# A change to a kernel

A Trainium2 kernel in Tile for eight cores. Each change is traced through the code before it is run; then its result is given, and at the end why.

## The inputs

From the reference program:

~~~python
D_MODEL = 2048
BATCH = 1
SEQ = 1024
DEPTH = 1
D_MIX = D_MODEL
SB_HEADS = 8
SB_HEAD_DIM = 128
SB_WIDTH = SB_HEADS * SB_HEAD_DIM
DF_HEADS = 8
DF_QK_DIM = 64
DF_V_DIM = 2 * DF_QK_DIM
DF_WIDTH = DF_HEADS * DF_V_DIM
ROPE_DIM = DF_QK_DIM // 4
ROPE_THETA = 500000.0
PLE_DIM = 256
Q_BLOCK = 128
NORM_EPS = 1e-6
SUBLN_EPS = 1e-5
LAMBDA_STD = 0.1
IN_SIZES = (SB_WIDTH, SB_WIDTH, SB_WIDTH, SB_WIDTH,
            DF_HEADS * 2 * DF_QK_DIM, DF_HEADS * 2 * DF_QK_DIM,
            DF_WIDTH, DF_WIDTH)
IN_COLS = sum(IN_SIZES)
kernel_name = "hybrid_stickbreak_diffattn_ple"
_drawn_inputs = setup_float32
def setup_float32(seed: int = 0) -> dict:
    key = jax.random.key(0)
    ks = jax.random.split(key, 16)
    f32 = jnp.float32
    nrm = lambda k, shape, scale: jax.random.normal(k, shape, f32) * scale
    return {
        "x": nrm(ks[0], (BATCH, SEQ, D_MODEL), 1.0),
        "p": nrm(ks[1], (DEPTH, BATCH, SEQ, PLE_DIM), 1.0),
        "norm_mix_g": 1.0 + nrm(ks[2], (DEPTH, D_MODEL), 0.02),
        "w_in": nrm(ks[3], (DEPTH, D_MODEL, IN_COLS), D_MODEL ** -0.5),
        "lambda_q1": nrm(ks[4], (DEPTH, DF_QK_DIM), LAMBDA_STD),
        "lambda_k1": nrm(ks[5], (DEPTH, DF_QK_DIM), LAMBDA_STD),
        "lambda_q2": nrm(ks[6], (DEPTH, DF_QK_DIM), LAMBDA_STD),
        "lambda_k2": nrm(ks[7], (DEPTH, DF_QK_DIM), LAMBDA_STD),
        "subln_g": 1.0 + nrm(ks[8], (DEPTH, DF_V_DIM), 0.02),
        "w_out": nrm(ks[9], (DEPTH, D_MIX, D_MODEL), D_MIX ** -0.5),
        "norm_ple_g": 1.0 + nrm(ks[10], (DEPTH, D_MODEL), 0.02),
        "w_ple_gate": nrm(ks[11], (DEPTH, D_MODEL, D_MODEL), D_MODEL ** -0.5),
        "w_ple_proj": nrm(ks[12], (DEPTH, PLE_DIM, D_MODEL), PLE_DIM ** -0.5),
        "norm_final_g": 1.0 + nrm(ks[13], (D_MODEL,), 0.02),
    }
def setup_float32(seed=0):
    import zlib
    import numpy as np
    out = dict(_drawn_inputs(seed))
    spreads = {}
    factors = {'norm_mix_g': 3.93,
     'lambda_k1': 6.312,
     'lambda_q2': 6.707,
     'subln_g': 69.371,
     'norm_ple_g': 200.0,
     'norm_final_g': 21.283,
     'p': 3.172,
     'w_ple_gate': 4.517,
     'w_ple_proj': 3.175}
    for name, (base, spread) in spreads.items():
        noise = np.random.default_rng([zlib.crc32(name.encode()), seed]).standard_normal(out[name].shape)
        drawn = base * np.exp(spread * noise) if base else spread * noise
        out[name] = __import__('jax').numpy.asarray(drawn.astype(out[name].dtype))
    for name, factor in factors.items():
        out[name] = (out[name] * factor).astype(out[name].dtype)
    return out
def setup_inputs():
    return {k: jnp.asarray(v).astype(jnp.bfloat16) for k, v in setup_float32(0).items()}
~~~

## The kernel

This version passes the check below. Parts that the changes do not touch are left out, as marked.

~~~python
import ml_dtypes
import numpy as np
import concourse.bass as bass
from concourse.libnrt import PhysicalAddress, get_dma_mask_from_physical, logical_to_physical_core_id
from concourse import mybir
F32 = mybir.dt.float32
BF16 = mybir.dt.bfloat16
F16 = mybir.dt.float16
# ... lines 9 to 15 stand in the diff
KB = 16
SB_SCALE = 128 ** -0.5
DF_SCALE = 0.125
# ... lines 19 to 25 stand in the diff
    taken, to = 0, []
    phys = [logical_to_physical_core_id(first + r, node, trn_type="TRN2") for r in range(8)]
    free = {r: get_dma_mask_from_physical(arm.pa.phys, ph) for r, ph in enumerate(phys)}
    masks = {}
    for r in sorted(range(8), key=lambda r: bin(free[r]).count("1")):
        mine = [e for e in range(16) if (free[r] & ~taken) >> e & 1][:2]
        masks[r] = sum(1 << e for e in mine)
        taken |= masks[r]
    for r in range(8):
        to.append((PhysicalAddress.from_phys(phys[r], node_id=node), masks[r]))
    return arm.logical % 8, to
def _to_first(arm):
    node = arm.node_id_4
    ph = logical_to_physical_core_id(arm.logical - arm.logical % 8, node, trn_type="TRN2")
    return PhysicalAddress.from_phys(ph, node_id=node), get_dma_mask_from_physical(arm.pa.phys, ph)
def _rope_tables():
    inv = (500000.0 ** (-np.arange(0, 16, 2, dtype=np.float32) / 16.0)).astype(np.float32)
# ... lines 43 to 47 left out
    for base in (0, 64):
        cos[base:base + 8] = c
        cos[base + 8:base + 16] = c
        sin[base:base + 8] = s
        sin[base + 8:base + 16] = s
        for i in range(8):
            rot[base + 8 + i, base + i] = -1.0
            rot[base + i, base + 8 + i] = 1.0
    return cos, sin, rot
def kernel(tc, ins, outs):
    nc = tc.nc
    x, p, w_in = ins["x"], ins["p"], ins["w_in"]
    out = outs[0]
    pid = nc.sync.partition_id()
    cos_np, sin_np, rot_np = _rope_tables()
    cos_d = nc.inline_tensor(cos_np.astype(np.float16), name="rope_cos")
    sin_d = nc.inline_tensor(sin_np.astype(np.float16), name="rope_sin")
# ... lines 65 to 70 stand in the diff
        big = st.enter_context(tc.tile_pool(name="big", bufs=1))
        con = st.enter_context(tc.tile_pool(name="con", bufs=1))
        tmp = st.enter_context(tc.tile_pool(name="tmp", bufs=2))
        sml = st.enter_context(tc.tile_pool(name="sml", bufs=4))
        psm = st.enter_context(tc.tile_pool(name="psm", bufs=2, space=bass.MemoryType.PSUM))
        K = 1024
        xT = [big.tile([128, S], BF16, name=f"xT{k}", tag=f"xT{k}", offset=k * 2 * K) for k in range(KB)]
        o = 32 * K
        wseg = {}
        for nm in ("sbk", "sbq", "dfk", "dfq", "sbg", "dfg"):
            wseg[nm] = big.tile([128, KB, 128], BF16, name="w" + nm, tag="w" + nm, offset=o)
            o += 4 * K
        wv = big.tile([128, KB, 256], BF16, name="wv", tag="wv", offset=o)
        o = 64 * K
        wo = [None] * KB
        for k in range(8):
            wo[k] = big.tile([128, D], BF16, name=f"wo{k}", tag=f"wo{k}", offset=o)
            o += 4 * K
        od = o
# ... lines 90 to 93 left out
        aoff = {}
        cur = 128 * K
        def at(nm, shape, dt, nbytes):
            nonlocal cur
            t = big.tile(shape, dt, name=nm, tag=nm, offset=cur)
            aoff[nm] = cur
            cur += nbytes
            return t
        def small(ap, shape, nm, dt=BF16, eng=None):
            t = con.tile(shape, dt, name=nm, tag=nm)
            (eng or nc.sync).dma_start(out=t[:], in_=ap)
            return t
# ... lines 106 to 110 left out
        eye_f = small(eye_d[:, :], [128, 128], "eye_f", F32, nc.scalar)
        lam_t = con.tile([128, 4, 64], BF16, name="lam_t")
        for n, nm in enumerate(("lambda_q1", "lambda_k1", "lambda_q2", "lambda_k2")):
            nc.scalar.dma_start(out=lam_t[:, n, :], in_=ins[nm][:, :].to_broadcast([128, 64]))
        sub_b = small(ins["subln_g"][0].rearrange("(p o) -> p o", o=1), [128, 1], "sub_b", eng=nc.scalar)
        for j in range(8):
            if j % 2 == 0:
                for nm in ("sbk", "sbq"):
                    nc.sync.dma_start(out=wseg[nm][:, 2 * j:2 * j + 4, :], in_=wsl(nm)[:, 2 * j:2 * j + 4, :])
            nc.sync.dma_start_transpose(out=xr[j][:], in_=x[0, :, j * 256:(j + 1) * 256])
        for h in range(2):
            nc.sync.dma_start(out=wseg["dfk"][:, h * 8:h * 8 + 8, :], in_=wsl("dfk")[:, h * 8:h * 8 + 8, :])
        cosT = big.tile([128, S], F16, name="cosT", tag="cosT", offset=od)
        sinT = big.tile([128, S], F16, name="sinT", tag="sinT", offset=od + 4 * K)
        wple = big.tile([128, 2, D], BF16, name="wple", tag="wple", offset=od + 24 * K)
        eye_b = con.tile([128, 128], BF16, name="eye_b")
        nc.vector.tensor_copy(eye_b[:], eye_f[:])
        eye_h = big.tile([128, 128], F16, name="eye_h", tag="eye_h", offset=od + 2 * K)
        gm = con.tile([128, KB], F32, name="gm")
        nc.vector.tensor_copy(gm[:], gm_b[:])
        ones = con.tile([128, 128], BF16, name="ones")
        nc.vector.memset(ones[:], 1.0)
# ... lines 133 to 146 stand in the diff
            v = sml.tile([128, 1], F32, name="v", tag="v")
            nc.gpsimd.tensor_scalar(out=v[:], in0=ssum, scalar1=1.0 / n, scalar2=eps, op0=OP.mult, op1=OP.add)
            nc.gpsimd.tensor_tensor(out=dst, in0=v[:], in1=mhalf[:], op=OP.pow)
        def startup():
            kps = psm.tile([128, S], F32, name="kps", tag="s")
            qps = psm.tile([128, S], F32, name="qps", tag="s")
            sqs, adds = [], []
            for kb in range(KB):
                raw = xr[kb // 2][:, kb % 2, :]
                nc.vector.tensor_scalar(out=xT[kb][:], in0=raw, scalar1=gm[:, kb:kb + 1], scalar2=None, op0=OP.mult)
                if kb < 2:
                    nc.scalar.activation((acc_b if kb else acc_a)[:], raw, AF.Square)
                else:
                    sq = tmp.tile([128, S], BF16, name="sq", tag="w2", bufs=4)
                    nc.scalar.activation(sq[:], raw, AF.Square)
                    if kb < 12:
                        adds.append((nc.gpsimd, acc_b, sq) if kb in (3, 5, 7, 9) else (nc.vector, acc_a, sq))
                    else:
                        sqs.append(sq)
                if len(adds) > 1 or (kb > 11 and adds):
                    e, acc, sq = adds.pop(0)
# ... lines 168 to 171 left out
                for nm, ps in (("sbk", kps), ("sbq", qps)):
                    for h in range(2):
                        sl = slice(h * 512, (h + 1) * 512)
# ... lines 175 to 190 left out
            for h in range(2):
                sl = slice(h * 512, (h + 1) * 512)
                rp = psm.tile([128, 512], F32, name="rp", tag="t", bufs=1)
                for t in range(4):
                    nc.tensor.matmul(rp[:, t * 128:(t + 1) * 128], rstd[:, h * 4 + t:h * 4 + t + 1].to_broadcast([128, 128]),
                                     eye_f[:], start=True, stop=True)
                nc.vector.tensor_copy(rstd_bc[:, sl], rp[:])
                if h == 0:
                    fill(0.8)
                for ps, dst in ((kps, kT), (qps, qT)):
                    nc.vector.tensor_tensor(out=dst[:, sl], in0=ps[:, sl], in1=rstd_bc[:, sl], op=OP.mult)
            ready.append(1)
            release()
            fill(3.0)
        avb = psm.tile([128, 4, 128], F32, name="avb", tag="av", bufs=1)
        turns = [0, 0]
        def slot(half):
            turns[half] ^= 1
            return avb[:, 2 * half + turns[half], :]
        later, held, ready = [], [], []
        def release():
            while held:
                held.pop(0)()
        def group(nm, h):
            ps = psm.tile([128, 512], F32, name="ps", tag="p")
            for kb in range(KB):
                nc.tensor.matmul(ps[:], wseg[nm][:, kb, :], xT[kb][:, h * 512:(h + 1) * 512],
                                 start=(kb == 0), stop=(kb == KB - 1))
                yield 0.263
            return ps
        def proj_gate(nm, h, dst):
            ps = yield from group(nm, h)
            sl = slice(h * 512, (h + 1) * 512)
            gs = tmp.tile([128, 512], F32, name="gs", tag="gs", bufs=3)
            nc.vector.scalar_tensor_tensor(out=gs[:], in0=ps[:], scalar=0.5, in1=rstd_bc[:, sl], op0=OP.mult, op1=OP.mult)
            sg = tmp.tile([128, 512], F32, name="sg", tag="gs", bufs=3)
            nc.scalar.activation(sg[:], gs[:], AF.Tanh)
            nc.vector.scalar_tensor_tensor(out=dst[:, sl], in0=sg[:], scalar=1.0, in1=gs[:], op0=OP.add, op1=OP.mult)
        def proj_v(t):
            ps = psm.tile([128, 256], F32, name="pv", tag="p")
            for kb in range(KB):
                nc.tensor.matmul(ps[:], xT[kb][:, t * 128:(t + 1) * 128], wv[:, kb, :],
                                 start=(kb == 0), stop=(kb == KB - 1))
                yield 0.131
            held.append(lambda: nc.scalar.activation(v_sb[t][:], ps[:], AF.Copy, scale=rstd[:, t:t + 1]))
            if ready:
                release()
        def proj_rope(nm, h):
            ps = yield from group(nm, h)
            sl = slice(h * 512, (h + 1) * 512)
            q0 = tmp.tile([128, 512], F16, name="q0", tag="q0", bufs=1)
            sc = DF_SCALE if nm == "dfq" else 1.0
            qc = big.tile([128, 512], F16, name="qc", tag="qc", offset=od + 6 * K)
            qs = big.tile([128, 512], F16, name="qs", tag="qs", offset=od + 7 * K)
            def turned():
                nc.vector.scalar_tensor_tensor(out=q0[:], in0=ps[:], scalar=sc, in1=rstd_bc[:, sl], op0=OP.mult, op1=OP.mult)
                nc.vector.tensor_tensor(out=qc[:], in0=q0[:], in1=cosT[:, sl], op=OP.mult)
                nc.vector.tensor_tensor(out=qs[:], in0=q0[:], in1=sinT[:, sl], op=OP.mult)
            held.append(turned)
            if ready:
                release()
            def tail():
                pr = psm.tile([128, 512], F32, name="pr", tag="p")
                nc.tensor.matmul(pr[:], eye_h[:], qc[:], start=True, stop=False)
                nc.tensor.matmul(pr[:], rot_b[:], qs[:], start=False, stop=True)
                if nm == "dfq":
                    for c in range(2):
                        r = slice(c * 64, c * 64 + 64)
                        nc.scalar.activation(qz[c][r, sl], pr[r, :], AF.Copy)
# ... lines 260 to 266 stand in the diff
                nc.tensor.transpose(ptp[:, k, :], p_s[:, k * 128:(k + 1) * 128], eye_b[:])
# ... lines 268 to 301 stand in the diff
            nm, g = streams[0]
            try:
                cost = next(g)
            except StopIteration:
                streams.pop(0)
                done.add(nm)
                return 0.0
            if ready:
                for e in later:
                    e[0] -= 1
            for e in [e for e in later if e[0] <= 0]:
                later.remove(e)
                e[1]()
            return cost
        debt = [0.0]
        def fill(us):
            debt[0] += us
            while debt[0] > 0 and streams:
                debt[0] -= step()
        def need(*names):
            for nm in names:
                while nm not in done:
                    debt[0] -= step()
        def flush():
            if any(e[1].__name__ == "tail" for e in later):
                fill(2.0)
            for e in [e for e in later if e[1].__name__ == "tail"]:
                later.remove(e)
                e[1]()
        def sb_a(i):
            W = (i + 1) * 128
# ... lines 333 to 344 stand in the diff
            nc.vector.tensor_tensor_scan(out=P[:, 0:W][:, ::-1], data0=nb[:, 0:W][:, ::-1],
                                         data1=zero[:, 0:1].to_broadcast([128, W]), initial=1.0, op0=OP.mult, op1=OP.add)
            w = tmp.tile([128, S], BF16, name="w", tag="w2", bufs=4)
            nc.vector.tensor_tensor(out=w[:, 0:W], in0=P[:, 1:W + 1], in1=P[:, 0:W], op=OP.subtract)
            yield
            tp = psm.tile([128, S], BF16, name="tp", tag="t", bufs=1)
            for j in range(i + 1):
                nc.tensor.transpose(tp[:, j * 128:(j + 1) * 128], w[:, j * 128:(j + 1) * 128], eye_b[:])
            wT = tmp.tile([128, S], BF16, name="wT", tag="w2", bufs=4)
            nc.scalar.activation(wT[:, 0:W], tp[:, 0:W], AF.Copy)
            need(f"v{i}")
            yield
# ... lines 357 to 370 stand in the diff
            W = (i + 1) * 128
            pp = tmp.tile([128, 2, S], BF16, name="pp", tag="f4")
            sm = sml.tile([128, 2], F32, name="sm", tag="sm")
            nm = sml.tile([128, 2], F32, name="nm", tag="nm")
            for c in range(2):
                s = psm.tile([128, S], F32, name="s", tag="s")
                for c0 in range(0, W, 512):
                    c1 = min(W, c0 + 512)
                    last = c1 == W
                    nc.tensor.matmul(s[:, c0:c1], qz[c][:, i * 128:(i + 1) * 128], kd[:, c0:c1], start=True, stop=not last)
                    if last:
                        nc.tensor.matmul(s[:, i * 128:W], eye_b[:], tri_b[:], start=False, stop=True)
                nc.vector.tensor_reduce(out=nm[:, c:c + 1], in_=s[:, 0:W], axis=AX.X, op=OP.max, negate=True)
                nc.scalar.activation(pp[:, c, 0:W], s[:, 0:W], AF.Exp, bias=nm[:, c:c + 1], accum_out=sm[:, c:c + 1])
                if c == 0:
                    fill(0.4)
# ... lines 387 to 392 left out
            nc.vector.scalar_tensor_tensor(out=a[:, 0:W], in0=pp[:, 1, 0:W], scalar=rr[:, 0:1], in1=pp[:, 0, 0:W], op0=OP.mult, op1=OP.add)
            yield
            tp = psm.tile([128, S], BF16, name="tp", tag="t", bufs=1)
            for j in range(i + 1):
                nc.tensor.transpose(tp[:, j * 128:(j + 1) * 128], a[:, j * 128:(j + 1) * 128], eye_b[:])
            aT = tmp.tile([128, S], BF16, name="aT", tag="w2", bufs=4)
            nc.scalar.activation(aT[:, 0:W], tp[:, 0:W], AF.Copy)
            need(f"v{i}")
            yield
            av = slot(0)
            for j in range(i + 1):
                nc.tensor.matmul(av[:], aT[:, j * 128:(j + 1) * 128], v_sb[j][:, 128:256], start=(j == 0), stop=(j == i))
            ss = sml.tile([128, 1], F32, name="ss2", tag="ss")
            jk = tmp.tile([128, 128], F32, name="jk", tag="rb", bufs=1)
            nc.scalar.activation(jk[:], av[:], AF.Square, scale=rc[:, 0:1], accum_out=ss[:])
            r2 = sml.tile([128, 1], F32, name="r2", tag="r2")
# ... lines 409 to 417 stand in the diff
            nc.gpsimd.memset(qz[c][:], 0.0)
        rec_s = con.tile([128, 8, 128], BF16, name="rec_s")
# ... lines 420 to 457 stand in the diff
            e12 = con.tile([128, 2], F32, name="e12")
# ... lines 459 to 466 stand in the diff
            if 0 <= n < len(live):
                g, at_ = live[n]
                if at_ == st:
                    next(g, None)
                    live[n][1] += 1
        for n in range(len(seq) + 4):
            f = amount[n]
            if n == 4:
                nlam = scalars()
            stage(n - 3, 4)
            stage(n - 2, 2)
            stage(n - 1, 1)
            if n < len(seq):
                kind, i = seq[n]
                live.append([(sb_a if kind == "s" else df_a)(i), 0])
                stage(n, 0)
            fill(f * 0.6)
# ... lines 484 to 587 stand in the diff
~~~

## The check

Each version is built for the chip and then run in the instruction-level simulator with its race detector on. The run must end, and the outputs must be finite and agree with the reference within bounds. A version can fail by a data race, a semaphore race, a deadlock, NaN or inf, wrong values, a read of memory that it has not written, or a refusal by the build. The simulator fills memory that was never written with NaN and refuses most reads of bytes that still belong to an earlier tile. Tile gives a tile its slot at its first write; tiles of one tag take their slots in the order in which the code first writes them, while other ready work may be reordered; a deadlock over slots is found when the kernel is built.

## Change 1, to the kernel above

~~~diff
--- before.py
+++ after.py
@@ -9,7 +9,6 @@
 AF = mybir.ActivationFunctionType
 OP = mybir.AluOpType
 AX = mybir.AxisListType
-CORES = ("core_a", "core_b", "hbm")
 S = 1024
 D = 2048
 NT = 8
@@ -19,7 +18,7 @@
 LAMBDA_INIT = 0.8 - 0.6
 GROUPS = [list(range(8))]
 def input_shard_spec():
-    return {"p": (None, None, CORES, None)}
+    return {}
 def _chip(arm):
     node = arm.node_id_4
     first = arm.logical - arm.logical % 8
@@ -65,6 +64,8 @@
     rot_d = nc.inline_tensor(rot_np.astype(np.float16), name="rope_rot")
     eye_d = nc.inline_tensor(np.eye(128, dtype=np.float32), name="eye_tab")
     tri_np = np.where(np.arange(128)[None, :] <= np.arange(128)[:, None], 0.0, -1e30).astype(np.float32)
+    low_np = np.where(np.arange(128)[None, :] < np.arange(128)[:, None], 0.0, -1e30).astype(np.float32)
+    low_d = nc.inline_tensor(low_np.astype(ml_dtypes.bfloat16), name="low_tab")
     tri_d = nc.inline_tensor(tri_np.astype(ml_dtypes.bfloat16), name="tri_tab")
     from contextlib import ExitStack
     with ExitStack() as st:
@@ -133,14 +134,19 @@
         rstd = con.tile([128, NT], F32, name="rstd")
         qT = at("qT", [128, S], BF16, 2 * K)
         kT = at("kT", [128, S], BF16, 2 * K)
+        rstd_bc = at("rstd_bc", [128, S], F32, 4 * K)
         sil_s = at("sil_s", [128, S], BF16, 2 * K)
-        mix_s = at("mix_s", [128, S], BF16, 2 * K)
-        rstd_bc = at("rstd_bc", [128, S], F32, 4 * K)
         qz = [at(f"qz{c}", [128, S], F16, 2 * K) for c in range(2)]
         kd = at("kd", [128, S], F16, 2 * K)
         sil_d = at("sil_d", [128, S], BF16, 2 * K)
-        mix_d = at("mix_d", [128, S], BF16, 2 * K)
         v_sb = [at(f"v{t}", [128, 256], BF16, 512) for t in range(NT)]
+        rec = [at("rec0", [128, 8, 2, 64], BF16, 2 * K)]
+        mix = at("mix", [128, 16, 2, 64], BF16, 4 * K)
+        def part(i, n, sd):
+            return mix[:, 2 * i:2 * i + 2 * n, sd, :]
+        def split(ap):
+            return ap.rearrange("p (r c) -> p r c", c=64)
+        rec.append(con.tile([128, 8, 2, 64], BF16, name="rec1"))
         mhalf = con.tile([128, 1], F32, name="mhalf")
         nc.vector.memset(mhalf[:], -0.5)
         def rsqrt_pool(dst, ssum, n, eps):
@@ -260,7 +266,7 @@
                 else:
                     nc.scalar.activation(kd[:, sl], pr[:], AF.Copy)
             later.append([16, tail])
-        ple = con.tile([128, D], BF16, name="ple")
+        ple = con.tile([128, KB, 128], BF16, name="ple")
         def embed():
             ptp = psm.tile([128, 2, 128], BF16, name="ptp", tag="t", bufs=1)
             for k in range(2):
@@ -268,34 +274,125 @@
             pT = con.tile([128, 2, 128], BF16, name="pT")
             nc.scalar.activation(pT[:], ptp[:], AF.Copy)
             def rest(cb):
-                pq = psm.tile([128, 512], F32, name="pq", tag="p")
-                for k in range(2):
-                    nc.tensor.matmul(pq[:], pT[:, k, :], wple[:, k, cb * 512:(cb + 1) * 512], start=(k == 0), stop=(k == 1))
-                nc.scalar.activation(ple[:, cb * 512:(cb + 1) * 512], pq[:], AF.Copy, scale=0.5)
+                pq = psm.tile([128, 4, 128], F32, name="pq", tag="p")
+                for j in range(4):
+                    nb = cb * 4 + j
+                    for k in range(2):
+                        nc.tensor.matmul(pq[:, j, :], wple[:, k, nb * 128:(nb + 1) * 128], pT[:, k, :], start=(k == 0), stop=(k == 1))
+                nc.scalar.activation(ple[:, cb * 4:cb * 4 + 4, :], pq[:], AF.Copy, scale=0.5)
             for cb in range(4):
                 later.append([8 + 10 * cb, lambda cb=cb: rest(cb)])
             yield 0.2
-        def out_s(cb):
-            if cb < 2:
-                acc[cb] = psm.tile([128, 512], F32, name=f"acc{cb}", tag="p")[:]
-            elif cb == 2:
-                both = psm.tile([128, 2, 512], F32, name="acc23", tag="s")
-                acc[2], acc[3] = both[:, 0, :], both[:, 1, :]
-            for k in range(8):
-                nc.tensor.matmul(acc[cb], rec_s[:, k, :], wo[k][:, cb * 512:(cb + 1) * 512], start=(k == 0), stop=False)
-                yield 0.263
-        def sb_gate():
-            yield from proj_gate("sbg", 0, sil_s)
-            yield from proj_gate("sbg", 1, sil_s)
-        def df_gate():
-            yield from proj_gate("dfg", 0, sil_d)
-            yield from proj_gate("dfg", 1, sil_d)
-        acc = [None] * 4
+        def clear(t, n):
+            for b in range(n):
+                nc.tensor.matmul(t[:, b * 8:b * 8 + 8, :] if n > 1 else t[:], zz[:].to_broadcast([1, 128]), zz[:].to_broadcast([1, 512]), start=True, stop=False)
+        oacc = {}
+        def out_proj(st_):
+            ts = [psm.tile([128, 8, 64], F32, name="oacc", tag="p") for _ in range(2)]
+            oacc[st_] = ts
+            for t in ts:
+                clear(t, 1)
+            yield 0.53
+            rows = slice(st_ * 64, st_ * 64 + 64)
+            for nb in range(KB):
+                nc.tensor.matmul(ts[nb // 8][:, nb % 8, :], xl[rows, nb * 128:(nb + 1) * 128], eye_b[rows, rows], start=False, stop=False)
+            yield 0.53
+            for n, k in enumerate((0, 1, 2, 3, 4, 5, 6, 7, 10, 11, 12, 13, 14, 15, 8, 9)):
+                for nb in range(KB):
+                    nc.tensor.matmul(ts[nb // 8][:, nb % 8, :], wo[k][:, nb * 128:(nb + 1) * 128], rec[st_][:, k % 8, k // 8, :],
+                                     start=False, stop=(n == KB - 1 and nb % 8 == 7))
+                    if nb % 4 == 3:
+                        yield 0.131
+        hh, hTb, sqd = {}, {}, {}
+        def out_finish(st_):
+            hh[st_] = big.tile([128, KB, 64], F32, name=f"hh{st_}", tag=f"hh{st_}", offset=aoff["qT" if st_ == 0 else "rstd_bc"])
+            hTb[st_] = big.tile([128, KB, 64], BF16, name=f"hTb{st_}", tag=f"hTb{st_}", offset=aoff["sil_s"] if st_ == 0 else 80 * K)
+            sq = tmp.tile([128, KB, 64], BF16, name="sqh", tag="w2", bufs=4)
+            for b in range(2):
+                n = slice(b * 8, b * 8 + 8)
+                nc.vector.tensor_tensor(out=hTb[st_][:, n, :], in0=oacc[st_][b][:], in1=gplc[:, n].unsqueeze(2).to_broadcast([128, 8, 64]), op=OP.mult)
+                nc.scalar.activation(hh[st_][:, n, :], oacc[st_][b][:], AF.Copy)
+            nc.scalar.activation(sq[:], hh[st_][:], AF.Square)
+            sqd[st_] = sq
+        def row_rsqrt(st_, nm, sq):
+            ss = avb[0:64, 2 + st_, 0:1]
+            for nb in range(KB):
+                nc.tensor.matmul(ss, sq[:, nb, :], ones[:, 0:1], start=(nb == 0), stop=(nb == KB - 1))
+            v = sml.tile([64, 1], F32, name="vr", tag="v")
+            nc.vector.tensor_scalar(out=v[:], in0=ss, scalar1=1.0 / D, scalar2=1e-6, op0=OP.mult, op1=OP.add)
+            r = con.tile([64, 1], F32, name=f"{nm}{st_}")
+            nc.gpsimd.tensor_tensor(out=r[:], in0=v[:], in1=mhalf[0:64, :], op=OP.pow)
+            return r
+        def ple_scale(st_):
+            r = row_rsqrt(st_, "rple", sqd[st_])
+            yield
+            nc.tensor.matmul(avb[:, st_, 0:64], r[:].to_broadcast([64, 128]), eye_f[0:64, 0:64], start=True, stop=True)
+            bc[st_] = con.tile([128, 64], F32, name=f"bc{st_}")
+            nc.vector.tensor_scalar(out=bc[st_][:], in0=avb[:, st_, 0:64], scalar1=0.5, scalar2=None, op0=OP.mult)
+            yield
+        bc, gacc = {}, {}
+        def gate(st_):
+            g = psm.tile([128, KB, 64], F32, name="gacc", tag="s")
+            gacc[st_] = g
+            clear(g, 2)
+            yield 0.53
+            for n, k in enumerate(GORD):
+                for nb in range(KB):
+                    nc.tensor.matmul(g[:, nb, :], wg[k][:, nb * 128:(nb + 1) * 128], hTb[st_][:, k, :],
+                                     start=False, stop=(n == KB - 1 and nb % 8 == 7))
+                    if nb % 4 == 3:
+                        yield 0.131
+        h2g = {}
+        def gate_finish(st_):
+            u = tmp.tile([128, KB, 64], F32, name="u", tag="P")
+            sq = tmp.tile([128, KB, 64], BF16, name="sqf", tag="w2", bufs=4)
+            h2g[st_] = tmp.tile([128, KB, 64], BF16, name="h2g", tag="w2", bufs=4)
+            for b in range(4):
+                n = slice(b * 4, b * 4 + 4)
+                nc.vector.tensor_tensor(out=u[:, n, :], in0=gacc[st_][:, n, :], in1=bc[st_][:].unsqueeze(1).to_broadcast([128, 4, 64]), op=OP.mult)
+                nc.scalar.activation(u[:, n, :], u[:, n, :], AF.Tanh)
+                nc.vector.scalar_tensor_tensor(out=u[:, n, :], in0=u[:, n, :], scalar=1.0, in1=ple[:, n, st_ * 64:st_ * 64 + 64], op0=OP.add, op1=OP.mult)
+                nc.vector.tensor_tensor(out=hh[st_][:, n, :], in0=hh[st_][:, n, :], in1=u[:, n, :], op=OP.add)
+                nc.scalar.activation(sq[:, n, :], hh[st_][:, n, :], AF.Square)
+                nc.vector.tensor_tensor(out=h2g[st_][:, n, :], in0=hh[st_][:, n, :], in1=gfinc[:, n].unsqueeze(2).to_broadcast([128, 4, 64]), op=OP.mult)
+            sqd[st_] = sq
+        res = {}
+        def final_rows(st_):
+            r = row_rsqrt(st_, "rfin", sqd[st_])
+            yield
+            tr = psm.tile([64, KB, 128], BF16, name="tr", tag="s")
+            for nb in range(KB):
+                nc.tensor.transpose(tr[:, nb, :], h2g[st_][:, nb, :], eye_b[:])
+            res[st_] = tmp.tile([64, KB, 128], BF16, name="res", tag="f4")
+            nc.vector.tensor_scalar(out=res[st_][:, 0:8, :], in0=tr[:, 0:8, :], scalar1=r[:], scalar2=None, op0=OP.mult)
+            nc.scalar.activation(res[st_][:, 8:16, :], tr[:, 8:16, :], AF.Copy, scale=r[:])
+            yield
+        def gather(st_):
+            every = big.tile([128, 4, D], BF16, name=f"every{st_}", tag=f"every{st_}", offset=aoff["sil_s"] if st_ == 0 else 64 * K)
+            mine = res[st_][:].rearrange("p a b -> p (a b)")
+            base = st_ * 512
+            with tc.collective(replica_groups=GROUPS, shared_outs=[every[:]], sems=1) as cc:
+                for arm in tc.SwitchCoreId([mybir.EngineType.Pool, mybir.EngineType.SP], n=256):
+                    me = arm.logical % 8
+                    if me:
+                        pa, mask = _to_first(arm)
+                        cc.remote_dma(every[(me % 2) * 64:(me % 2) * 64 + 64, me // 2, :], mine, remote_sem=cc.sems[0],
+                                      pid=pa.pnc, routing_id=pa.rid, dma_engine_mask=mask)
+                    else:
+                        cc.wait_entry_barrier(synchronizes=[every[:]])
+                        n = 0
+                        for r in range(1, 8):
+                            ph = logical_to_physical_core_id(arm.logical + r, arm.node_id_4, trn_type="TRN2")
+                            n += bin(get_dma_mask_from_physical(ph, arm.pa.phys)).count("1")
+                        nc.sync.dma_start(out=out[0, base:base + 64, :], in_=mine)
+                        cc.wait_inc(cc.sems[0], n, acquire=[every[:]])
+                        nc.sync.dma_start(out=out[0, base + 64:base + 128, :], in_=every[64:128, 0, :])
+                        for r in range(1, 4):
+                            nc.sync.dma_start(out=out[0, base + r * 128:base + r * 128 + 128, :], in_=every[:, r, :])
         streams = [("dfk0", proj_rope("dfk", 0))] + [(f"v{t}", proj_v(t)) for t in range(4)]
-        streams += [("dfq0", proj_rope("dfq", 0))]
-        streams += [(f"v{t}", proj_v(t)) for t in range(4, 8)]
-        streams += [("dfk1", proj_rope("dfk", 1)), ("dfq1", proj_rope("dfq", 1))]
-        streams += [("sbg", sb_gate()), ("embed", embed()), ("dfg", df_gate())]
+        streams += [("dfq0", proj_rope("dfq", 0)), ("sbg0", proj_gate("sbg", 0, sil_s)), ("dfg0", proj_gate("dfg", 0, sil_d))]
+        streams += [("embed", embed()), ("v4", proj_v(4)), ("dfk1", proj_rope("dfk", 1)), ("v5", proj_v(5)), ("dfq1", proj_rope("dfq", 1))]
+        streams += [("v6", proj_v(6)), ("v7", proj_v(7)), ("sbg1", proj_gate("sbg", 1, sil_s)), ("dfg1", proj_gate("dfg", 1, sil_d))]
         done = set()
         sent = []
         def step():
@@ -333,12 +430,13 @@
             z = psm.tile([128, S], F32, name="z", tag="s")
             for c0 in range(0, W, 512):
                 c1 = min(W, c0 + 512)
-                nc.tensor.matmul(z[:, c0:c1], qT[:, i * 128:(i + 1) * 128], kT[:, c0:c1], start=True, stop=True)
+                last = c1 == W
+                nc.tensor.matmul(z[:, c0:c1], qT[:, i * 128:(i + 1) * 128], kT[:, c0:c1], start=True, stop=not last)
+                if last:
+                    nc.tensor.matmul(z[:, i * 128:W], eye_b[:], low_b[:], start=False, stop=True)
             nb = tmp.tile([128, S], F32, name="nb", tag="f4")
             nc.scalar.activation(nb[:, 0:W], z[:, 0:W], AF.Tanh, scale=-0.5 * SB_SCALE)
             nc.scalar.activation(nb[:, 0:W], nb[:, 0:W], AF.Copy, scale=0.5, bias=0.5)
-            nc.gpsimd.affine_select(out=nb[:, i * 128:W], in_=nb[:, i * 128:W], pattern=[[-1, 128]],
-                                    compare_op=OP.is_gt, fill=1.0, base=0, channel_multiplier=1)
             yield
             P = tmp.tile([128, S + 8], F32, name="P", tag="P")
             nc.vector.memset(P[:, W:W + 1], 1.0)
@@ -357,14 +455,18 @@
             av = slot(0)
             for j in range(i + 1):
                 nc.tensor.matmul(av[:], v_sb[j][:, 0:128], wT[:, j * 128:(j + 1) * 128], start=(j == 0), stop=(j == i))
-            nc.scalar.activation(mix_s[:, i * 128:(i + 1) * 128], av[:], AF.Copy)
-            yield
-            yield
-            yield
-        def gated(mix, sil):
-            for h in range(2):
-                sl = slice(h * 512, (h + 1) * 512)
-                nc.vector.tensor_tensor(out=mix[:, sl], in0=mix[:, sl], in1=sil[:, sl], op=OP.mult)
+            nc.scalar.activation(part(i, 1, 0), split(av), AF.Copy)
+            yield
+            yield
+            yield
+        def mixing(h):
+            sl = slice(h * 512, (h + 1) * 512)
+            nc.vector.tensor_tensor(out=part(4 * h, 4, 0), in0=part(4 * h, 4, 0), in1=split(sil_s[:, sl]), op=OP.mult)
+            tq = psm.tile([128, 512], BF16, name="tq", tag="t", bufs=1)
+            for j in range(4):
+                nc.tensor.transpose(tq[:, j * 128:(j + 1) * 128], on_all[:, j * 128:(j + 1) * 128], eye_b[:])
+            nc.vector.scalar_tensor_tensor(out=part(4 * h, 4, 1), in0=split(tq[:]), scalar=gsub[:, 0:1], in1=split(sil_d[:, sl]),
+                                           op0=OP.mult, op1=OP.mult)
         def df_a(i):
             need("dfk0", "dfq0", *(("dfk1", "dfq1") if i > 3 else ()))
             flush()
@@ -409,9 +511,10 @@
             rsqrt_pool(r2[:], ss[:], 128, 1e-5)
             nc.gpsimd.tensor_tensor(out=r2[:], in0=r2[:], in1=rc[:, 0:1], op=OP.mult)
             yield
-            nc.scalar.activation(mix_d[:, i * 128:(i + 1) * 128], av[:], AF.Copy, scale=r2[:])
-            yield
-            yield
+            nc.scalar.activation(on_all[:, (i % 4) * 128:(i % 4) * 128 + 128], av[:], AF.Copy, scale=r2[:])
+            yield
+            yield
+        on_all = con.tile([128, 512], BF16, name="on_all")
         zero = con.tile([128, 1], F32, name="zero")
         nc.gpsimd.memset(zero[:], 0.0)
         for c in range(2):
@@ -420,38 +523,48 @@
         rec_d = con.tile([128, 8, 128], BF16, name="rec_d")
         rot_b = small(rot_d[:, :], [128, 128], "rot_b", F16)
         tri_b = small(tri_d[:, :], [128, 128], "tri_b")
-        def a2a(dst, src):
+        low_b = small(low_d[:, :], [128, 128], "low_b")
+        def a2a(st_):
+            dst = rec[st_]
             with tc.collective(replica_groups=GROUPS, shared_outs=[dst[:]], sems=1) as cc:
                 for arm in tc.SwitchCoreId([mybir.EngineType.Pool], n=256):
                     me, to = _chip(arm)
                     cc.remote_dma_fused([
                         bass.RemoteDMATransfer(
-                            dma_engine_mask=mask, srcs=[src[:, r * 128:(r + 1) * 128]],
-                            dsts=[bass.Dst(dst[:, me, :], rid=pa.rid, pnc=pa.pnc, write_sem=cc.sems[0].sem)])
+                            dma_engine_mask=mask, srcs=[mix[:, st_ * 8 + r, :, :]],
+                            dsts=[bass.Dst(dst[:, me, :, :], rid=pa.rid, pnc=pa.pnc, write_sem=cc.sems[0].sem)])
                         for r, (pa, mask) in enumerate(to)])
                 cc.wait_inc(cc.sems[0], 16, acquire=[dst[:]])
+        zz = con.tile([1, 1], BF16, name="zz")
+        nc.vector.memset(zz[:], 0.0)
+        GORD = (0, 1, 2, 3, 6, 7, 4, 5, 8, 9, 10, 11, 12, 13, 14, 15)
         manual = tc.manual_schedule(engines={mybir.EngineType.PE, mybir.EngineType.Activation, mybir.EngineType.DVE})
         manual.__enter__()
         startup()
         for nm in ("sbg", "dfg"):
             nc.sync.dma_start(out=wseg[nm][:], in_=wsl(nm))
-        p_s = small(p[0, 0], [128, 256], "p_s")
+        p_s = con.tile([128, 256], BF16, name="p_s")
+        xl = con.tile([128, D], BF16, name="xl")
+        for st_ in range(2):
+            nc.sync.dma_start(out=p_s[st_ * 64:st_ * 64 + 64, :], in_=p[0, 0, bass.ds(pid * 64 + st_ * 512, 64), :])
         nc.sync.dma_start(out=wple[:], in_=ins["w_ple_proj"][0].rearrange("(kb p) n -> p kb n", p=128))
         for k in range(8):
             nc.sync.dma_start(out=wo[k][:], in_=ins["w_out"][0, k * 128:(k + 1) * 128, :])
-        xl = con.tile([128, D], BF16, name="xl")
-        nc.sync.dma_start(out=xl[:], in_=x[0, bass.ds(pid * 128, 128), :])
-        gple = small(ins["norm_ple_g"][:, :].to_broadcast([128, D]), [128, D], "gple")
+        for st_ in range(2):
+            nc.sync.dma_start(out=xl[st_ * 64:st_ * 64 + 64, :], in_=x[0, bass.ds(pid * 64 + st_ * 512, 64), :])
+        gplb = small(ins["norm_ple_g"][0].rearrange("(kb p) -> p kb", p=128), [128, KB], "gplb")
+        gfinb = small(ins["norm_final_g"].rearrange("(kb p) -> p kb", p=128), [128, KB], "gfinb")
+        gplc, gfinc = gplb[:, :], gfinb[:, :]
         for k in range(8, 16):
             wo[k] = big.tile([128, D], BF16, name=f"wo{k}", tag=f"wo{k}", offset=od + (k - 8) * 4 * K)
-        for k in (12, 13, 10, 11):
+        for k in (12, 13, 10, 11, 14, 15):
             nc.sync.dma_start(out=wo[k][:], in_=ins["w_out"][0, k * 128:(k + 1) * 128, :])
         gsub = con.tile([128, 1], F32, name="gsub")
         nc.vector.tensor_scalar(out=gsub[:], in0=sub_b[:], scalar1=1.0 - LAMBDA_INIT, scalar2=None, op0=OP.mult)
         def scalars():
             nlam = con.tile([128, 1], F32, name="nlam")
             d12 = con.tile([128, 2], F32, name="d12")
-            jl = con.tile([128, 64], F32, name="jl")
+            jl = tmp.tile([128, 64], F32, name="jl", tag="rb", bufs=1)
             for c in range(2):
                 nc.vector.scalar_tensor_tensor(out=jl[:], in0=lam_t[:, 2 * c, :], scalar=1.0, in1=lam_t[:, 2 * c + 1, :],
                                                op0=OP.mult, op1=OP.mult, accum_out=d12[:, c:c + 1])
@@ -459,8 +572,8 @@
             nc.scalar.activation(e12[:], d12[:], AF.Exp)
             nc.vector.scalar_tensor_tensor(out=nlam[:], in0=e12[:, 1:2], scalar=-LAMBDA_INIT, in1=e12[:, 0:1], op0=OP.add, op1=OP.subtract)
             return nlam
-        seq = [("s", i) for i in range(NT)] + [("d", i) for i in (1, 3, 5, 7, 6, 4, 2, 0)]
-        amount = [1.0 + 0.55 * (i + 1) if kind == "s" else 0.4 + 0.25 * (i + 1) for kind, i in seq] + [1.2] * 4
+        seq = [(kind, i) for kind in "sd" for i in range(4)] + [("s", i) for i in range(4, 8)] + [("d", i) for i in (7, 6, 5, 4)]
+        amount = [1.2 + 0.45 * (i + 1) for kind, i in seq[:8]] + [4.4] * 4 + [2.6] * 4 + [1.2] * 4
         nlam = None
         live = []
         def stage(n, st):
@@ -484,104 +597,48 @@
             stage(n - 3, 5)
             stage(n - 2, 3)
             fill(f * 0.4)
-            if "sbg" in done and n > 10 and not sent:
-                sent.append(1)
-                gated(mix_s, sil_s)
-                a2a(rec_s, mix_s)
-                streams.extend((f"o{c}", out_s(c)) for c in range(4))
-        need("dfg")
+            if n == 10:
+                need("sbg0", "dfg0", "embed")
+                mixing(0)
+                a2a(0)
+                streams.append(("o0", out_proj(0)))
+        need("sbg1", "dfg1")
         while later:
             debt[0] -= step()
-        tq = psm.tile([128, S], BF16, name="tq", tag="t", bufs=1)
-        for i in range(NT):
-            sl = slice(i * 128, (i + 1) * 128)
-            nc.tensor.transpose(tq[:, sl], mix_d[:, sl], eye_b[:])
-        for h in range(2):
-            sl = slice(h * 512, (h + 1) * 512)
-            nc.vector.scalar_tensor_tensor(out=mix_d[:, sl], in0=tq[:, sl], scalar=gsub[:, 0:1], in1=sil_d[:, sl],
-                                           op0=OP.mult, op1=OP.mult)
-        a2a(rec_d, mix_d)
-        need("o0", "o1", "o2", "o3")
         wg = [big.tile([128, D], BF16, name=f"wg{k}", tag=f"wg{k}", offset=(k * 4 + 32) % 64 * K) for k in range(KB)]
-        for w_, k in [(wg, 0), (wg, 1), (wo, 8), (wo, 9), (wo, 14), (wo, 15), (wg, 2), (wg, 3), (wg, 6), (wg, 7),
+        for w_, k in [(wg, 0), (wg, 1), (wo, 8), (wo, 9), (wg, 2), (wg, 3), (wg, 6), (wg, 7),
                       (wg, 4), (wg, 5)] + [(wg, k) for k in range(8, 16)]:
             src = ins["w_out" if w_ is wo else "w_ple_gate"]
             nc.sync.dma_start(out=w_[k][:], in_=src[0, k * 128:(k + 1) * 128, :])
-        hT = big.tile([128, KB, 128], BF16, name="hT", tag="hT", offset=aoff["kd"])
-        hh = big.tile([128, D], F32, name="hh", tag="hh", offset=aoff["qT"])
-        ss4 = con.tile([128, 4], F32, name="ss4")
-        def out_d(cb):
-            cs = slice(cb * 512, (cb + 1) * 512)
-            for k in range(8):
-                nc.tensor.matmul(acc[cb], rec_d[:, k, :], wo[8 + k][:, cs], start=False, stop=(k == 7))
-            nc.vector.tensor_tensor(out=hh[:, cs], in0=acc[cb], in1=xl[:, cs], op=OP.add)
-            hg = tmp.tile([128, 512], BF16, name="hg", tag="w2", bufs=4)
-            hgs.append(hg)
-            nc.vector.tensor_tensor(out=hg[:], in0=hh[:, cs], in1=gple[:, cs], op=OP.mult)
-            jk = tmp.tile([128, 512], F32, name="jk2", tag="gs", bufs=3)
-            nc.scalar.activation(jk[:], hh[:, cs], AF.Square, accum_out=ss4[:, cb:cb + 1])
-        def turn(cb):
-            hg = hgs[cb]
-            tp = psm.tile([128, 4, 128], BF16, name="htp", tag="t", bufs=1)
-            for j in range(4):
-                nc.tensor.transpose(tp[:, j, :], hg[:, j * 128:(j + 1) * 128], eye_b[:])
-            nc.scalar.activation(hT[:, cb * 4:(cb + 1) * 4, :], tp[:], AF.Copy)
-        hgs = []
-        out_d(0)
-        for cb in range(1, 4):
-            out_d(cb)
-            turn(cb - 1)
-        sst = con.tile([128, 1], F32, name="sst")
-        nc.vector.reduce_sum(out=sst[:], in_=ss4[:], axis=AX.X)
-        rple = con.tile([128, 1], F32, name="rple")
-        rsqrt_pool(rple[:], sst[:], D, 1e-6)
-        nc.gpsimd.tensor_scalar(out=rple[:], in0=rple[:], scalar1=0.5, scalar2=None, op0=OP.mult)
-        gfin = big.tile([128, D], BF16, name="gfin", tag="gfin", offset=od)
-        nc.sync.dma_start(out=gfin[:], in_=ins["norm_final_g"][:].rearrange("(o d) -> o d", o=1).to_broadcast([128, D]))
-        g01 = psm.tile([128, 2, 512], F32, name="g01", tag="s")
-        g23 = psm.tile([128, 2, 512], F32, name="g23", tag="s")
-        gac = [g01[:, 0, :], g01[:, 1, :], g23[:, 0, :], g23[:, 1, :]]
-        h2g = big.tile([128, D], F32, name="h2g", tag="h2g", offset=aoff["rstd_bc"])
-        st4 = con.tile([128, 4], F32, name="st4")
-        for cb in range(4):
-            for k in range(8):
-                nc.tensor.matmul(gac[cb], hT[:, k, :], wg[k][:, cb * 512:(cb + 1) * 512], start=(k == 0), stop=False)
-            if cb == 0:
-                turn(3)
-        for cb in range(4):
-            cs = slice(cb * 512, (cb + 1) * 512)
-            for k in range(8, KB):
-                nc.tensor.matmul(gac[cb], hT[:, k, :], wg[k][:, cs], start=False, stop=(k == KB - 1))
-            sg = tmp.tile([128, 512], F32, name="sg2", tag="gs", bufs=3)
-            nc.scalar.activation(sg[:], gac[cb], AF.Tanh, scale=rple[:])
-            nc.vector.scalar_tensor_tensor(out=sg[:], in0=sg[:], scalar=1.0, in1=ple[:, cs], op0=OP.add, op1=OP.mult)
-            nc.vector.tensor_tensor(out=hh[:, cs], in0=hh[:, cs], in1=sg[:], op=OP.add)
-            jk = tmp.tile([128, 512], F32, name="jk3", tag="gs", bufs=3)
-            nc.scalar.activation(jk[:], hh[:, cs], AF.Square, accum_out=st4[:, cb:cb + 1])
-            nc.gpsimd.tensor_tensor(out=h2g[:, cs], in0=hh[:, cs], in1=gfin[:, cs], op=OP.mult)
-        stt = con.tile([128, 1], F32, name="stt")
-        nc.vector.reduce_sum(out=stt[:], in_=st4[:], axis=AX.X)
-        rfin = con.tile([128, 1], F32, name="rfin")
-        rsqrt_pool(rfin[:], stt[:], D, 1e-6)
-        res = big.tile([128, D], BF16, name="res", tag="res", offset=aoff["kd"] + 4 * K)
-        nc.vector.tensor_scalar(out=res[:, 0:1024], in0=h2g[:, 0:1024], scalar1=rfin[:], scalar2=None, op0=OP.mult)
-        nc.scalar.activation(res[:, 1024:2048], h2g[:, 1024:2048], AF.Copy, scale=rfin[:])
+        mixing(1)
+        a2a(1)
+        need("o0")
+        out_finish(0)
+        streams.extend([("g0", gate(0)), ("o1", out_proj(1))])
+        fill(1.5)
+        sc = ple_scale(0)
+        next(sc)
+        fill(2.0)
+        next(sc)
+        need("g0")
+        gate_finish(0)
+        fill(6.0)
+        fr = final_rows(0)
+        next(fr)
+        need("o1")
+        out_finish(1)
+        next(fr)
+        gather(0)
+        streams.append(("g1", gate(1)))
+        sc = ple_scale(1)
+        fill(1.5)
+        next(sc)
+        fill(2.0)
+        next(sc)
+        need("g1")
+        gate_finish(1)
+        fr = final_rows(1)
+        next(fr)
+        next(fr)
+        gather(1)
         manual.__exit__(None, None, None)
-        every = big.tile([128, 8, D], BF16, name="every", tag="every", offset=64 * K)
-        with tc.collective(replica_groups=GROUPS, shared_outs=[every[:]], sems=1) as cc:
-            for arm in tc.SwitchCoreId([mybir.EngineType.Pool, mybir.EngineType.SP], n=256):
-                me = arm.logical % 8
-                if me:
-                    pa, mask = _to_first(arm)
-                    cc.remote_dma(every[:, me, :], res[:], remote_sem=cc.sems[0], pid=pa.pnc, routing_id=pa.rid,
-                                  dma_engine_mask=mask)
-                else:
-                    cc.wait_entry_barrier(synchronizes=[every[:]])
-                    n = 0
-                    for r in range(1, 8):
-                        ph = logical_to_physical_core_id(arm.logical + r, arm.node_id_4, trn_type="TRN2")
-                        n += bin(get_dma_mask_from_physical(ph, arm.pa.phys)).count("1")
-                    nc.sync.dma_start(out=out[0, 0:128, :], in_=res[:])
-                    cc.wait_inc(cc.sems[0], n, acquire=[every[:]])
-                    for r in range(1, 8):
-                        nc.sync.dma_start(out=out[0, r * 128:(r + 1) * 128, :], in_=every[:, r, :])
~~~

### Trace

1. The hunks in order.
- The `CORES` tuple goes and `input_shard_spec` returns `{}`; `p` arrives whole.
- A `low_np`/`low_d` table is added.
- The `at` list is re-ordered. `mix_s` and `mix_d` become `mix` [128,16,2,64]; `rec0` (big) and `rec1` (con) are added.
- `ple` and `embed` are transposed, still in PSUM tags "t" and "p".
- New functions: `out_proj` (tag "p"), `gate` (tag "s"), `row_rsqrt` (bank `avb`), finish stages, `gather`. Streams are re-ordered.
- `sb_a` masks by matmul. `mixing` and `on_all` are new.
- `a2a(st_)`; `p_s` and `xl` are loaded in halves; wo14 and wo15 load early.
- `jl` moves to tag "rb". `seq` is interleaved, and the tail runs in two halves.

2. Addresses from 128K: qT 128, kT 130, rstd_bc 132–136, sil_s 136, qz 138–142, kd 142, sil_d 144, v 146–150, rec0 150–152, mix 152–156. The list ended at 154K before, so it grows 2K. In con, `gple` (4K) leaves, and rec1 (2K), on_all (1K) and low_b (256 B) arrive. No overflow shows.

3. Late overlays. hh0 takes 128–132K (qT, kT), hh1 132–136K, hTb0 136–138K, every0 136–152K, hTb1 80–82K (in wo4), every1 64–80K (wo0–3). Does every0 hit live bytes? `gather(0)` follows `need("g0")`, the last reader of hTb0, and `need("o0")`, the last reader of rec0. `mixing(1)`, the last reader of sil_d, is earlier still. hTb1 and every1 are written after `need("o1")`, the last reader of wo0–7. All close.

4. Early weights. `for k in (12, 13, 10, 11, 14, 15)` now fills wo14 and wo15 at od+24K..od+32K, exactly the 8K of `wple`, whose DMA stands a few lines above. `embed` reads wple only later, in the loop. Is wple overwritten before it is read? A tile's release depends on all its accessors, including ones traced later, so wo14 waits for the `rest` matmuls. Those depend on no wo, and `o0` stands behind `embed` in `streams`; in that order there is no cycle.

5. Could wo14 take the bytes before wple? Their tags differ, and ready work can be reordered. If the `xr` tiles sit at 4K steps from od, xr6 alone frees wo14's half while wple needs xr7 too; wo14 first would be a slot cycle through `embed`. The lines giving xr its offsets are left out, so this remains a possible build deadlock, not a shown one. wple has the earlier program position.

6. Schedule. `seq` is s0–3 (n 0–3), d0–3 (n 4–7), s4–7 (n 8–11), d7,6,5,4 (n 12–15). Stage 4 of unit m, which writes `on_all`, runs at n=m+3. d3 (n=7) writes `on_all` slot 3 at the head of n=10; `mixing(0)` comes at the end of n=10, after it and after `need("sbg0", "dfg0", "embed")`. d7 next writes slot 3 at n=15, after the transposes. The last unit, d4 at 15, ends stage 4 at n=18, inside `range(len(seq) + 4)`. `scalars()` at n=4 precedes d0's start. Closed.

7. Streams. `df_a` for i≤3 touches columns below 512 and needs only dfk0 and dfq0. qc and qs have one slot each: dfk1's tail counts 16 steps, and v5's 16 yields lie before dfq1; sbg0 covers dfq0's tail. Embed's `rest` at 8, 18, 28, 38 steps falls within v4, dfk1, v5 (48 steps). Therefore no `later` allocation of tag "p" is left when `oacc` takes both slots. dfq1's tail falls in v6.

8. PSUM sums: "s" 2×2 banks, "t" 1, "p" 2, "av" 1, total 8. gacc is 16·64·4 = 4 KiB and tr 16·128·2 = 4 KiB, both fitting "s". oacc is 8·64·4 = 2 KiB. In tag "p", `out_finish(0)` is written before o1 runs.

9. Accumulation. `clear` starts each whole bank with zeros, then every slice uses `start=False`. By the Trainium skill's PSUM page one first matmul sets the bits for its columns, so all later ones add, and no second clear touches the bank while open. In `pq`, each j starts and ends before the next start, which clears bits and not data. In `avb`, the row sums begin when no other av group is open.

10. Row tiles. In `out_proj(1)` the clear has K=1 at partition 0, and `xl[rows, ...]` has K=64 at partition 64, into the same bank. The TensorE page says disjoint row groups may run concurrently, and the PSUM page warns about different row tiles of one tiling mode. K=1 and K=64 are different tile sizes, for which the Trainium skill does not say. For ts[0] the full 512-column clear of ts[1] is issued between; for ts[1] eight 64-column slices precede nb=8. A bank conflict is possible, not established. For st_=0 the row groups overlap.

11. Values. `low_np` keeps column < row, as `is_gt` did; elsewhere z is near −1e30, tanh gives 1, and 0.5+0.5 = 1, the old fill. `part` pairs two 64-token blocks with `split`'s [128,2,64]. Block st_·8+r goes to core r, matching rows pid·64+st_·512 of x and p. `rec[:, k % 8, k // 8, :]` picks stick-breaking heads for k<8, differential after. x enters PSUM through the identity. `bc` is 0.5·r, ple is halved, and ple token columns st_·64 match p_s partitions.

12. Operands. Transposing h2g [128,64] gives tr [64,128]; r is [64,1], matching `res`. GpSimd's pow reads v and mhalf in SBUF, not PSUM. Every new DVE `tensor_tensor` has at most one PSUM input, and its SBUF operands begin at partition 0.

13. Slots in "w2" (4): sqh0, sqf0, h2g0, sqh1, sqf1, h2g1. sqf1 takes sqh0's slot, long read; h2g1 takes sqf0's, read by `final_rows(0)`. "f4" holds res0 and res1, and "P" holds two `u`. No cycle.

14. Collectives. Each a2a destination receives eight transfers over two engines each, 16 increments, waited as 16. Each `rec` is used by one exchange, so no second write meets an earlier reader. In `gather` core r lands at half r%2, column r//2; out rows base+64r follow. Core 0 reads only `every[64:128, 0, :]` and columns 1–3, never the unwritten half. `n` sums the senders' mask bits as before.

15. No certain fault was found. The riskiest access is wo14 over wple, held off by the release that waits for embed's reads (step 4), with the reordering in step 5 left open; the row-tile neighbour in step 10 is second. The forecast is a pass with real doubt.

Verdict before the run: it passes the check (chance of passing: 62 in 100).

### Result

The version read memory that it had not written, or went out of bounds.

~~~text
concourse.bass_interp.WorkerFailure: Worker process crashed during simulation: 1 (exit code 1), 2 (exit code 1), 3 (exit code 1), 4 (exit code 1), 5 (exit code 1), 6 (exit code 1), 7 (exit code 1), 8 (exit code 1)
Worker 1 raised RuntimeError: Attempt to read data for sbuf tensor wo8_494 (id: 108) accessed memory that's potentially conflicting with
- cosT_182 (line 124, id: 52)
(The other workers' errors are in this exception's `raised`, and on stderr.)
~~~

## Trying a fix

The message refuses a read of `wo8_494` (id 108): its bytes still belong to `cosT_182` (line 124, id 52), both at `od`. `out_proj(0)` reads `wo[8]` after 1.06 + 56 × 0.131 = 8.40 of its budget. Printed fills through the loop total 3.8 + 51.4 + 3.2, plus 2.0 from the flush at d0: 60.4. Earlier streams cost 50.63, so about 9.8 reaches o0. Thus the loop traces reads of `wo[8]` and probably `wo[9]` before their loads, which the change leaves after the loop while starting o0 at n=10. Both loads must precede the reads, and that of wo9 must also follow dfq1's writes of `qc` and `qs`. At n=12, `df_a(7)` has required dfk1 and dfq1 and flushed their tails. n=10 guarantees neither. Other `wo` and `wg` loads already precede their readers.

~~~diff
--- before.py
+++ after.py
@@ -598,4 +598,7 @@
             stage(n - 2, 3)
             fill(f * 0.4)
+            if n == 12:
+                for k in (8, 9):
+                    nc.sync.dma_start(out=wo[k][:], in_=ins["w_out"][0, k * 128:(k + 1) * 128, :])
             if n == 10:
                 need("sbg0", "dfg0", "embed")
@@ -607,5 +610,5 @@
             debt[0] -= step()
         wg = [big.tile([128, D], BF16, name=f"wg{k}", tag=f"wg{k}", offset=(k * 4 + 32) % 64 * K) for k in range(KB)]
-        for w_, k in [(wg, 0), (wg, 1), (wo, 8), (wo, 9), (wg, 2), (wg, 3), (wg, 6), (wg, 7),
+        for w_, k in [(wg, 0), (wg, 1), (wg, 2), (wg, 3), (wg, 6), (wg, 7),
                       (wg, 4), (wg, 5)] + [(wg, k) for k in range(8, 16)]:
             src = ins["w_out" if w_ is wo else "w_ple_gate"]
~~~

Through n=12 the printed fills give about 49, below the 50.63 that precedes o0, so both loads are traced well before the reads at 8.40. They wait for the last uses of `cosT`, `eye_h`, `sinT`, `qc` and `qs`, all traced by then, so no slot cycle is expected. No bytes are added. The main doubt is a second fault hidden behind the first, in the accumulation row tiles, the overlays of the tail or the two gathers. Chance of passing: 72 in 100.

The patched version failed with a semaphore race.

~~~text
concourse.bass_interp.WorkerRaceCondition: Worker process crashed during simulation: 3 (exit code 1), 7 (exit code 1)
Worker 3 raised bass_rust.SemaphoreRace: core 6 (I-3664) increments semaphore 255:monotonic_255 from 50 to 52 and is ordered neither after Pool (I-2878)'s wait for it >= 48 nor after core 2 (I-2863) (incremented it to 34), core 3 (I-2863) (incremented it to 36), core 1 (I-2863) (incremented it to 38), core 4 (I-2863) (incremented it to 40), core 0 (I-2863) (incremented it to 42), core 7 (I-2863) (incremented it to 44), core 5 (I-2863) (incremented it to 46), core 6 (I-2863) (incremented it to 48), which that wait counted: on hardware it may land first and be what that wait saw instead.
(The other workers' errors are in this exception's `raised`, and on stderr.)
~~~

### A second try, on top of the first

The first fault is gone: the read of `wo[8]` passes, and one it hid shows. On worker 3, core 6's I-3664 raises semaphore 255 from 50 to 52, ordered neither after Pool's I-2878 wait for 48 nor after the eight I-2863 increments, 34 to 48. At 2 per core each round is 16, so 48 likely belongs to the third collective, `gather(0)`, and I-3664 likely belongs to `gather(1)`. Both exchanges deliver data to every core; `gather(0)` delivers only to core 0, so core 6's next signal learns nothing of core 2. The change made two gathers from one. The repair keeps both halves' computation but sends them in one final collective. Its `every` lies over wo0 to wo7, read by o1 after `rec[1]` arrives, ordering its signals after the second exchange's waits.

~~~diff
--- before.py
+++ after.py
@@ -368,8 +368,7 @@
             nc.scalar.activation(res[st_][:, 8:16, :], tr[:, 8:16, :], AF.Copy, scale=r[:])
             yield
-        def gather(st_):
-            every = big.tile([128, 4, D], BF16, name=f"every{st_}", tag=f"every{st_}", offset=aoff["sil_s"] if st_ == 0 else 64 * K)
-            mine = res[st_][:].rearrange("p a b -> p (a b)")
-            base = st_ * 512
+        def gather():
+            every = big.tile([128, 8, D], BF16, name="every", tag="every", offset=64 * K)
+            mine = [res[h][:].rearrange("p a b -> p (a b)") for h in range(2)]
             with tc.collective(replica_groups=GROUPS, shared_outs=[every[:]], sems=1) as cc:
                 for arm in tc.SwitchCoreId([mybir.EngineType.Pool, mybir.EngineType.SP], n=256):
@@ -377,6 +376,7 @@
                     if me:
                         pa, mask = _to_first(arm)
-                        cc.remote_dma(every[(me % 2) * 64:(me % 2) * 64 + 64, me // 2, :], mine, remote_sem=cc.sems[0],
-                                      pid=pa.pnc, routing_id=pa.rid, dma_engine_mask=mask)
+                        for h in range(2):
+                            cc.remote_dma(every[(me % 2) * 64:(me % 2) * 64 + 64, h * 4 + me // 2, :], mine[h], remote_sem=cc.sems[0],
+                                          pid=pa.pnc, routing_id=pa.rid, dma_engine_mask=mask)
                     else:
                         cc.wait_entry_barrier(synchronizes=[every[:]])
@@ -385,9 +385,11 @@
                             ph = logical_to_physical_core_id(arm.logical + r, arm.node_id_4, trn_type="TRN2")
                             n += bin(get_dma_mask_from_physical(ph, arm.pa.phys)).count("1")
-                        nc.sync.dma_start(out=out[0, base:base + 64, :], in_=mine)
-                        cc.wait_inc(cc.sems[0], n, acquire=[every[:]])
-                        nc.sync.dma_start(out=out[0, base + 64:base + 128, :], in_=every[64:128, 0, :])
-                        for r in range(1, 4):
-                            nc.sync.dma_start(out=out[0, base + r * 128:base + r * 128 + 128, :], in_=every[:, r, :])
+                        for h in range(2):
+                            nc.sync.dma_start(out=out[0, h * 512:h * 512 + 64, :], in_=mine[h])
+                        cc.wait_inc(cc.sems[0], 2 * n, acquire=[every[:]])
+                        for h in range(2):
+                            nc.sync.dma_start(out=out[0, h * 512 + 64:h * 512 + 128, :], in_=every[64:128, h * 4, :])
+                            for r in range(1, 4):
+                                nc.sync.dma_start(out=out[0, h * 512 + r * 128:h * 512 + r * 128 + 128, :], in_=every[:, h * 4 + r, :])
         streams = [("dfk0", proj_rope("dfk", 0))] + [(f"v{t}", proj_v(t)) for t in range(4)]
         streams += [("dfq0", proj_rope("dfq", 0)), ("sbg0", proj_gate("sbg", 0, sil_s)), ("dfg0", proj_gate("dfg", 0, sil_d))]
@@ -632,5 +634,4 @@
         out_finish(1)
         next(fr)
-        gather(0)
         streams.append(("g1", gate(1)))
         sc = ple_scale(1)
@@ -644,4 +645,4 @@
         next(fr)
         next(fr)
-        gather(1)
+        gather()
         manual.__exit__(None, None, None)
~~~

One gather leaves no later collective whose signals could pass its wait, and `every` is placed and sized as in the passing kernel. It takes 64K to 96K, over wo0 to wo7 and `hTb[1]`, whose readers are traced before it. Each sender makes two transfers, so the count is 2n. Both `res` tiles fit the two slots of "f4". Doubts are whether the third collective was read rightly, and wrong values or a PSUM fault not yet reached. Chance of passing: 76 in 100.

The patched version passed the check.

The passing run bears out both patches together: the n=12 loads close the first fault and the single gather ends the race. Which collective reached 48 stays inferred, and the patched version was not run on a chip. The patch cures both. It gives up sending the first half before the second is computed. The first forecast's "about 49" counts a second `flush` at d7; without it the printed fills give 46.6.

## Why change 1 failed

The check's text gives the first rule: most reads of bytes that still belong to an earlier tile are refused, and this one was. Before the change `out_s` read only `range(8)`, and `out_d` read the rest after the loads.

The second rule: another core's increment that a `>=` wait did not count must be ordered after that wait or after the increments it counted. One closing gather had no later signal to order.

A chip would be harmed by the first fault: the code puts the load after the read, so rotary-table bits would enter the product as weights (not run).

The trace in hindsight. No step visited the load of wo8 and wo9. Step 4 followed wo14 and wo15 only, and step 7 stopped its stream count at `oacc`. Adding all the printed fills, those of `startup`, `df_a` and `flush` with `amount`, against the yields in `streams` would have shown them running past `dfg1` to the fifteenth k inside the loop, while the load list stood below it; `amount` alone, 51.4 against 50.6, does not reach that far. `need("o0")` after that list guarantees only that o0 is finished there, not that it starts there.

Step 14 counted increments within each collective and did not ask what orders one collective's signals after the waits of the one before, or after the increments that those waits counted.

Step 15's "No certain fault was found" is therefore false, and so are its forecast of a pass and its choice of wo14 over wple as the riskiest access.

Step 5's reordering, which step 15 leaves open, cannot happen: of tiles placed by offset that overlap, Tile keeps the first writes in program order, each waiting for the last use of the tiles written earlier on its bytes, and the DMA of `wple` is written before that of wo14. The failing version was indeed built and reached the simulator, and the patched version keeps wo14 and wo15 in the early loads. Step 10's row-tile neighbours also stand unchanged in the patched version; the simulator pass settles nothing about them on a chip.

To carry over. When work that reads a loaded tile moves into a generator driven by a time budget, add up the budget to the earliest point where that read can be issued, and check that the tile's load is written before it. A later `need` bounds only the end. When one collective is split in two, check too what orders the second one's signals after every core's wait in the first, or after the increments that this wait counted; a gather to one core tells the others nothing.
